# A change to a kernel

A Trainium2 kernel in Tile for eight cores. Each change is traced through the code before it is run; then its result is given, and at the end why.

## The inputs

From the reference program:

~~~python
D_MODEL = 1024
BATCH = 1
SEQ = 1024
DEPTH = 1
MIX_WIDTH = D_MODEL
CONV_WIDTH = MIX_WIDTH // 2
CONV_GROUPS = 8
CONV_GROUP_DIM = CONV_WIDTH // CONV_GROUPS
CONV_K = 3
SB_WIDTH = MIX_WIDTH - CONV_WIDTH
SB_HEADS = 8
SB_HEAD_DIM = SB_WIDTH // SB_HEADS
Q_BLOCK = 128
PROJ_WIDTH = 3 * CONV_WIDTH + 3 * SB_WIDTH
N_GROUPS = 4
EXPERTS_PER_GROUP = 8
N_EXPERTS = N_GROUPS * EXPERTS_PER_GROUP
TOP_K = 2
D_EXPERT = D_MODEL // 2
DISPATCH_BLOCK = 256
EPS = 1e-6
kernel_name = "hymba_conv_stickbreak_hiermoe"
_drawn_inputs = setup_float32
def setup_float32(seed: int = 0) -> dict:
    key = jax.random.key(0)
    ks = jax.random.split(key, 20)
    f32 = jnp.float32
    nrm = lambda k, shape, s: jax.random.normal(k, shape, f32) * s
    gain = lambda k, shape: 1.0 + 0.02 * jax.random.normal(k, shape, f32)
    return {
        "x": jax.random.normal(ks[0], (BATCH, SEQ, D_MODEL), f32),
        "norm_mix_w": gain(ks[1], (DEPTH, D_MODEL)),
        "w_in": nrm(ks[2], (DEPTH, D_MODEL, PROJ_WIDTH), D_MODEL ** -0.5),
        "conv_w": nrm(ks[3], (DEPTH, CONV_K, CONV_WIDTH), CONV_K ** -0.5),
        "q_norm_w": gain(ks[4], (DEPTH, SB_HEAD_DIM)),
        "k_norm_w": gain(ks[5], (DEPTH, SB_HEAD_DIM)),
        "group_norm_conv_w": gain(ks[6], (DEPTH, CONV_GROUPS, CONV_GROUP_DIM)),
        "group_norm_attn_w": gain(ks[7], (DEPTH, SB_HEADS, SB_HEAD_DIM)),
        "w_out": nrm(ks[8], (DEPTH, MIX_WIDTH, D_MODEL), MIX_WIDTH ** -0.5),
        "norm_ffn_w": gain(ks[9], (DEPTH, D_MODEL)),
        "w_group": nrm(ks[10], (DEPTH, D_MODEL, N_GROUPS), D_MODEL ** -0.5),
        "b_group": nrm(ks[11], (DEPTH, N_GROUPS), 0.01),
        "w_expert": nrm(ks[12], (DEPTH, D_MODEL, N_EXPERTS), D_MODEL ** -0.5),
        "b_expert": nrm(ks[13], (DEPTH, N_EXPERTS), 0.01),
        "w1": nrm(ks[14], (DEPTH, N_EXPERTS, D_MODEL, D_EXPERT), D_MODEL ** -0.5),
        "w3": nrm(ks[15], (DEPTH, N_EXPERTS, D_MODEL, D_EXPERT), D_MODEL ** -0.5),
        "w2": nrm(ks[16], (DEPTH, N_EXPERTS, D_EXPERT, D_MODEL), D_EXPERT ** -0.5),
    }
def setup_float32(seed=0):
    import zlib
    import numpy as np
    out = dict(_drawn_inputs(seed))
    spreads = {}
    factors = {'q_norm_w': 4.857,
     'k_norm_w': 4.541,
     'group_norm_conv_w': 3.256,
     'group_norm_attn_w': 3.355,
     'norm_ffn_w': 3.024,
     'b_group': 6.345,
     'b_expert': 5.432}
    for name, (base, spread) in spreads.items():
        noise = np.random.default_rng([zlib.crc32(name.encode()), seed]).standard_normal(out[name].shape)
        drawn = base * np.exp(spread * noise) if base else spread * noise
        out[name] = __import__('jax').numpy.asarray(drawn.astype(out[name].dtype))
    for name, factor in factors.items():
        out[name] = (out[name] * factor).astype(out[name].dtype)
    return out
def setup_inputs():
    return {k: jnp.asarray(v).astype(jnp.bfloat16) for k, v in setup_float32(0).items()}
~~~

## The kernel

This version passes the check below.

~~~python
import concourse.bass as bass
import concourse.tile as tile
from concourse import mybir
BF = mybir.dt.bfloat16
F32 = mybir.dt.float32
I32 = mybir.dt.int32
F16 = mybir.dt.float16
ALU = mybir.AluOpType
ACTF = mybir.ActivationFunctionType
AX = mybir.AxisListType
GROUPS = [list(range(8))]
EPS = 1e-6
C8 = ("core_a", "core_b", "hbm")
JT = 3
JC = JT * 128
def input_shard_spec():
    return {
        "conv_w": (None, None, C8),
        "group_norm_conv_w": (None, C8, None),
        "group_norm_attn_w": (None, C8, None),
        "w1": (None, C8, None, None),
        "w3": (None, C8, None, None),
        "w2": (None, ("core_a", "core_b"), None, "hbm"),
    }
def kernel(tc, ins, outs):
    nc = tc.nc
    out = outs[0]
    x = ins["x"][0]
    w_in = ins["w_in"][0]
    w_out = ins["w_out"][0]
    pid = nc.sync.partition_id()
    xh_dram = nc.dram_tensor("xh_all", [1024, 1024], BF)
    cpool_cm = tc.sbuf_pool(name="const", bufs=1)
    cp = cpool_cm.__enter__()
    wpool_cm = tc.sbuf_pool(name="weights", bufs=1)
    wp = wpool_cm.__enter__()
    front_cm = tc.sbuf_pool(name="front", bufs=1)
    fp = front_cm.__enter__()
    work_cm = tc.sbuf_pool(name="work", bufs=2)
    wk = work_cm.__enter__()
    win = fp.tile([128, 8, 384], BF, name="win")
    seg = [1536, 2048, 0, 512, 1024, 2560]
    w2t = wp.tile([128, 8, 4, 512], BF, name="w2t")
    w2f = w2t[:].rearrange("p e m f -> p (e m f)")
    xt = [w2f[:, i * 1024:(i + 1) * 1024] for i in range(8)]
    rows = cp.tile([24, 128], BF, name="rows")
    brow = cp.tile([1, 512], BF, name="brow")
    nc.sync.dma_start(out=xt[0], in_=x[0:128, :])
    for s, b in enumerate(seg):
        nc.sync.dma_start(
            out=win[:, :, s * 64:(s + 1) * 64],
            in_=w_in[:, bass.ds(pid * 64 + b, 64)].rearrange("(k p) c -> p k c", p=128),
        )
    nc.scalar.dma_start(out=rows[0:8, :], in_=ins["norm_mix_w"][0].rearrange("(k p) -> k p", p=128))
    nc.scalar.dma_start(out=rows[8:16, :], in_=ins["norm_ffn_w"][0].rearrange("(k p) -> k p", p=128))
    nc.scalar.dma_start(out=rows[16:17, 0:64], in_=ins["group_norm_conv_w"][0])
    nc.scalar.dma_start(out=rows[16:17, 64:128], in_=ins["group_norm_attn_w"][0])
    nc.scalar.dma_start(out=brow[0:1, 0:64], in_=ins["conv_w"][0, 1:2, :])
    nc.scalar.dma_start(out=brow[0:1, 64:128], in_=ins["conv_w"][0, 0:1, :])
    nc.scalar.dma_start(out=brow[0:1, 128:192], in_=ins["conv_w"][0, 2:3, :])
    nc.scalar.dma_start(out=brow[0:1, 192:256], in_=ins["q_norm_w"][:, :])
    nc.scalar.dma_start(out=brow[0:1, 256:320], in_=ins["k_norm_w"][:, :])
    nc.scalar.dma_start(out=brow[0:1, 320:324], in_=ins["b_group"][:, :])
    nc.scalar.dma_start(out=brow[0:1, 324:356], in_=ins["b_expert"][:, :])
    for i in range(1, 8):
        nc.sync.dma_start(out=xt[i], in_=x[i * 128:(i + 1) * 128, :])
    wout = wp.tile([128, 8, 1024], BF, name="wout")
    nc.sync.dma_start(out=wout[0:64], in_=w_out[0:512, :].rearrange("(c p) d -> p c d", p=64))
    nc.sync.dma_start(out=wout[64:128], in_=w_out[512:1024, :].rearrange("(c p) d -> p c d", p=64))
    wr = cp.tile([128, 8, 36], BF, name="wr")
    nc.scalar.dma_start(out=wr[:, :, 0:4], in_=ins["w_group"][0].rearrange("(k p) c -> p k c", p=128))
    nc.scalar.dma_start(out=wr[:, :, 4:36], in_=ins["w_expert"][0].rearrange("(k p) c -> p k c", p=128))
    xown = cp.tile([128, 1024], BF, name="xown")
    nc.sync.dma_start(out=xown[:], in_=x[bass.ds(pid * 128, 128), :])
    w1s, w3s, w2s = [], [], []
    w13 = wp.tile([128, 8, 8, 512], BF, name="w13")
    for e in range(4):
        a = w13[:, 2 * e]
        b = w13[:, 2 * e + 1]
        w1s.append(a)
        w3s.append(b)
        nc.sync.dma_start(out=a, in_=ins["w1"][0, e].rearrange("(k p) h -> p k h", p=128))
        nc.sync.dma_start(out=b, in_=ins["w3"][0, e].rearrange("(k p) h -> p k h", p=128))
    for e in range(4, 8):
        nc.sync.dma_start(out=w2t[:, e], in_=ins["w2"][0, e].rearrange("(k p) h -> p k h", p=128))
    pidv = nc.vector.partition_id()
    zb = cp.tile([128, 128], BF, name="zb")
    nc.gpsimd.memset(zb[:], 0.0)
    ob = cp.tile([128, 128], BF, name="ob")
    nc.gpsimd.memset(ob[:], 1.0)
    zf = cp.tile([128, 128], F32, name="zf")
    nc.gpsimd.memset(zf[:], 0.0)
    def diag(name, base, src, dt):
        t = cp.tile([128, 128], dt, name=name)
        nc.gpsimd.affine_select(out=t[:], in_=src[:], pattern=[[1, 128]], compare_op=ALU.not_equal,
                                fill=1.0, base=base, channel_multiplier=-1)
        return t
    identb = diag("identb", 0, zb, BF)
    identf = diag("identf", 0, zf, F32)
    S1 = diag("S1", -1, zb, BF)
    S2 = diag("S2", -2, zb, BF)
    E1 = diag("E1", 127, zb, BF)
    E2 = diag("E2", 126, zb, BF)
    maskb = cp.tile([128, 128], BF, name="maskb")
    nc.gpsimd.affine_select(out=maskb[:], in_=zb[:], pattern=[[-1, 128]], compare_op=ALU.is_gt,
                            fill=-30000.0, base=0, channel_multiplier=1)
    tri = cp.tile([128, 128], BF, name="tri")
    nc.gpsimd.affine_select(out=tri[:], in_=ob[:], pattern=[[1, 128]], compare_op=ALU.is_gt,
                            fill=0.0, base=0, channel_multiplier=-1)
    iota16 = cp.tile([128, JC], F16, name="iota16")
    nc.gpsimd.iota(iota16[:], pattern=[[1, JC]], base=0, channel_multiplier=0, allow_small_or_imprecise_dtypes=True)
    pidx = cp.tile([128, 1], F32, name="pidx")
    nc.gpsimd.iota(pidx[:], pattern=[[1, 1]], base=0, channel_multiplier=1, allow_small_or_imprecise_dtypes=True)
    tbase = cp.tile([128, 8], F32, name="tbase")
    nc.gpsimd.iota(tbase[:], pattern=[[128, 8]], base=0, channel_multiplier=0, allow_small_or_imprecise_dtypes=True)
    mhalf = cp.tile([128, 8], F32, name="mhalf")
    nc.gpsimd.memset(mhalf[:], -0.5)
    def rsq(dst, src):
        n = src.shape[-1]
        nc.gpsimd.tensor_tensor(out=dst, in0=src, in1=mhalf[:, 0:n], op=ALU.pow)
    ps_cm = tc.psum_pool(name="psA", bufs=1)
    pp = ps_cm.__enter__()
    vecs = cp.tile([128, 24], F32, name="vecs")
    pv = pp.tile([128, 512], F32, name="small", bufs=2)
    nc.tensor.matmul(pv[:, 0:17], rows[0:17, :], identb[0:17, 0:17], start=True, stop=True)
    nc.vector.tensor_copy(out=vecs[:, 0:17], in_=pv[:, 0:17])
    bc = cp.tile([128, 512], F32, name="bc")
    pb = pp.tile([128, 512], F32, name="small", bufs=2)
    nc.tensor.matmul(pb[:, 0:356], ob[0:1, :], brow[0:1, 0:356], start=True, stop=True)
    nc.vector.tensor_copy(out=bc[:, 0:356], in_=pb[:, 0:356])
    gqk = cp.tile([128, 64], F32, name="gqk")
    nc.vector.tensor_mul(out=gqk[:], in0=bc[:, 192:256], in1=bc[:, 256:320])
    w3c = bc[:, 0:192].rearrange("p (i c) -> p i c", i=3)
    gn = vecs[:, 16:17]
    Wh = fp.tile([128, 8, 384], BF, name="Wh")
    Wl = fp.tile([128, 8, 384], BF, name="Wl")
    for k in range(8):
        nc.scalar.activation(out=Wh[:, k], in_=win[:, k], func=ACTF.Copy, scale=vecs[:, k:k + 1])
        nc.vector.scalar_tensor_tensor(out=Wl[:, k], in0=win[:, k], scalar=vecs[:, k:k + 1], in1=Wh[:, k],
                                       op0=ALU.mult, op1=ALU.subtract)
    wrg = cp.tile([128, 8, 36], F32, name="wrg")
    for k in range(8):
        nc.gpsimd.tensor_scalar(out=wrg[:, k], in0=wr[:, k], scalar1=vecs[:, 8 + k:9 + k], scalar2=None, op0=ALU.mult)
    QKT = fp.tile([128, 8, 3, 128], BF, name="QKT")
    ytx = cp.tile([128, 8, 256], BF, name="ytx")
    yrx = cp.tile([128, 8, 256], BF, name="yrx")
    msx = fp.tile([128, 8], F32, name="msx")
    rstd = fp.tile([128, 8], F32, name="rstd")
    Ths, Tls, dvs, prs_, yns, scs = [], [], [], [], [], []
    W = [{} for _ in range(8)]
    def stats(lo, hi):
        for i in range(lo, hi):
            jx = wk.tile([128, 1024], BF, name="jx", bufs=1)
            nc.scalar.activation(out=jx[:], in_=xt[i], func=ACTF.Square, scale=1.0 / 32, accum_out=msx[:, i:i + 1])
        nc.gpsimd.tensor_scalar(out=msx[:, lo:hi], in0=msx[:, lo:hi], scalar1=EPS, scalar2=None, op0=ALU.add)
        rsq(rstd[:, lo:hi], msx[:, lo:hi])
    def a1(i):
        pT = pp.tile([128, 8, 128], BF, name="pT")
        for k in range(8):
            nc.tensor.transpose(pT[:, k], xt[i][:, k * 128:(k + 1) * 128], identb[:])
        xT = wk.tile([128, 8, 128], BF, name="xT")
        if i < 4:
            nc.vector.tensor_copy(out=xT[:], in_=pT[:])
        else:
            nc.scalar.copy(out=xT[:], in_=pT[:])
        W[i]["xT"] = xT
    def a2(i, l):
        if l == 0:
            W[i]["pj"] = pp.tile([128, 512], F32, name="pj", bufs=2)
        pj, xT = W[i]["pj"], W[i]["xT"]
        w = (Wh, Wl)[l]
        for k in range(8):
            nc.tensor.matmul(pj[:, 0:384], xT[:, k], w[:, k], start=(l == 0 and k == 0), stop=(l == 1 and k == 7))
        if l == 1:
            pr = wk.tile([128, 576], F32, name="pr", bufs=3)
            nc.scalar.activation(out=pr[:, 0:384], in_=pj[:, 0:384], func=ACTF.Copy, scale=rstd[:, i:i + 1])
            W[i]["pr"] = pr
    def b1(i):
        pr = W[i]["pr"]
        st = wk.tile([128, 2], F32, name="st")
        sq = wk.tile([128, 2, 64], F32, name="sq")
        for a in range(2):
            nc.vector.tensor_tensor_reduce(out=sq[:, a], in0=pr[:, a * 64:a * 64 + 64], in1=pr[:, a * 64:a * 64 + 64],
                                           scale=1.0 / 64, scalar=EPS, op0=ALU.mult, op1=ALU.add, accum_out=st[:, a:a + 1])
        rqk = wk.tile([128, 2], F32, name="rqk")
        rsq(rqk[:], st[:])
        W[i]["rqk"] = rqk
        u = wk.tile([128, 64], F32, name="u")
        nc.gpsimd.tensor_mul(out=u[:], in0=pr[:, 192:256], in1=pr[:, 256:320])
        W[i]["u"] = u
    def b2(i):
        pr, rqk, u = W[i]["pr"], W[i]["rqk"], W[i]["u"]
        kn = wk.tile([128, 64], F32, name="kn")
        nc.vector.scalar_tensor_tensor(out=kn[:], in0=pr[:, 64:128], scalar=rqk[:, 1:2], in1=gqk[:],
                                       op0=ALU.mult, op1=ALU.mult)
        qk = wk.tile([128, 3, 128], BF, name="qk")
        nc.vector.tensor_scalar(out=qk[:, 0, 0:64], in0=pr[:, 0:64], scalar1=rqk[:, 0:1], scalar2=None, op0=ALU.mult)
        nc.vector.scalar_tensor_tensor(out=qk[:, 0, 64:128], in0=pr[:, 0:64], scalar=rqk[:, 0:1], in1=qk[:, 0, 0:64],
                                       op0=ALU.mult, op1=ALU.subtract)
        knb = kn[:].unsqueeze(1).broadcast_to([128, 2, 64])
        nc.gpsimd.tensor_copy(out=qk[:, 1].rearrange("p (a d) -> p a d", a=2), in_=knb)
        nc.gpsimd.tensor_sub(out=qk[:, 2].rearrange("p (a d) -> p a d", a=2), in0=knb,
                             in1=qk[:, 1].rearrange("p (a d) -> p a d", a=2))
        W[i]["qk"] = qk
        nc.gpsimd.tensor_mul(out=pr[:, 384:576].rearrange("p (i c) -> p i c", i=3), in0=w3c,
                             in1=u[:].unsqueeze(1).broadcast_to([128, 3, 64]))
        Th = fp.tile([128, 192], BF, name=f"Th{i % 4}")
        Tl = fp.tile([128, 192], BF, name=f"Tl{i % 4}")
        nc.gpsimd.tensor_copy(out=Th[:], in_=pr[:, 320:512])
        W[i]["Th"], W[i]["Tl"] = Th, Tl
    def b2t(i):
        nc.vector.tensor_sub(out=W[i]["Tl"][:], in0=W[i]["pr"][:, 320:512], in1=W[i]["Th"][:])
    def b3q(i):
        qk = W[i]["qk"]
        pq = pp.tile([128, 3, 128], BF, name="small", bufs=2)
        for a in range(3):
            nc.tensor.transpose(pq[:, a], qk[:, a], identb[:])
        nc.scalar.copy(out=QKT[:, i], in_=pq[:])
    def b3s(i):
        Th, Tl = W[i]["Th"], W[i]["Tl"]
        sh = pp.tile([128, 128], F32, name="small", bufs=2)
        nc.tensor.matmul(sh[:], S1[:], Th[:, 0:128], start=True, stop=False)
        if i > 0:
            Ph, Pl = W[i - 1]["Th"], W[i - 1]["Tl"]
            nc.tensor.matmul(sh[:], E1[:], Ph[:, 0:128], start=False, stop=False)
            nc.tensor.matmul(sh[:], E1[:], Pl[:, 0:128], start=False, stop=False)
            nc.tensor.matmul(sh[:, 64:128], E2[:], Ph[:, 128:192], start=False, stop=False, skip_group_check=True)
            nc.tensor.matmul(sh[:, 64:128], E2[:], Pl[:, 128:192], start=False, stop=False, skip_group_check=True)
        nc.tensor.matmul(sh[:, 64:128], S2[:], Th[:, 128:192], start=False, stop=False, skip_group_check=True)
        nc.tensor.matmul(sh[:, 64:128], S2[:], Tl[:, 128:192], start=False, stop=False, skip_group_check=True)
        nc.tensor.matmul(sh[:], S1[:], Tl[:, 0:128], start=False, stop=True)
        W[i]["sh"] = sh
    def b4(i):
        pr, sh = W[i]["pr"], W[i]["sh"]
        dvf = wk.tile([128, 64], F32, name="dvf")
        nc.vector.tensor_sub(out=dvf[:], in0=sh[:, 0:64], in1=pr[:, 320:384])
        yn = wk.tile([128, 128], F32, name="yn", bufs=4)
        sc = wk.tile([128, 2], F32, name="sc", bufs=4)
        nc.vector.tensor_add(out=yn[:, 0:64], in0=sh[:, 64:128], in1=pr[:, 512:576])
        dv = fp.tile([128, 2, 64], BF, name=f"dv{i}")
        nc.gpsimd.tensor_copy(out=dv[:, 0], in_=dvf[:])
        nc.gpsimd.tensor_sub(out=dv[:, 1], in0=dvf[:], in1=dv[:, 0])
        nc.gpsimd.tensor_mul(out=yn[:, 0:64], in0=yn[:, 0:64], in1=pr[:, 128:192])
        W[i]["dv"], W[i]["yn"], W[i]["sc"] = dv, yn, sc
    def b5(i):
        yn, sc = W[i]["yn"], W[i]["sc"]
        sq3 = wk.tile([128, 64], F32, name="sq3")
        nc.vector.tensor_tensor_reduce(out=sq3[:], in0=yn[:, 0:64], in1=yn[:, 0:64], scale=1.0 / 64, scalar=EPS,
                                       op0=ALU.mult, op1=ALU.add, accum_out=sc[:, 0:1])
    def chunks(i):
        n = (i + 1) * 128
        return [(512, n), (0, 512)] if n > 512 else [(0, n)]
    def c1(i, c):
        w = W[i]
        n = (i + 1) * 128
        if c == 0:
            w["Pt"] = wk.tile([128, 1024], F32, name="Pt")
            w["hi"] = wk.tile([128, 1024], BF, name="hi")
            w["lo"] = wk.tile([128, 1024], BF, name="lo")
        if c >= len(chunks(i)):
            return
        lo_k, hi_k = chunks(i)[c]
        m = hi_k - lo_k
        ka, kb_ = lo_k // 128, hi_k // 128
        z = pp.tile([128, 512], F32, name="z") if c == 0 else pp.tile([128, 512], F32, name="pj", bufs=2)
        qs = QKT[:, i, 0]
        zz = z[:, 0:m].rearrange("p (t s) -> p t s", s=128)
        nc.tensor.matmul(zz, qs, QKT[:, ka:kb_, 1], start=True, stop=False)
        if hi_k == n:
            nc.tensor.matmul(z[:, m - 128:m], identb[:], maskb[:], start=False, stop=False, skip_group_check=True)
        nc.tensor.matmul(zz, qs, QKT[:, ka:kb_, 2], start=False, stop=True)
        kap = wk.tile([128, 512], F32, name="kap")
        nc.scalar.activation(out=kap[:, 0:m], in_=z[:, 0:m], func=ACTF.Sigmoid, scale=-0.125)
        w["kap%d" % c] = kap
    def c1s(i, c):
        if c >= len(chunks(i)):
            return
        lo_k, hi_k = chunks(i)[c]
        m = hi_k - lo_k
        Pt, kap = W[i]["Pt"], W[i]["kap%d" % c]
        init = 1.0 if c == 0 else Pt[:, hi_k:hi_k + 1]
        nc.vector.tensor_tensor_scan(out=Pt[:, lo_k:hi_k][:, ::-1], data0=kap[:, 0:m][:, ::-1],
                                     data1=kap[:, 0:m][:, ::-1], initial=init, op0=ALU.mult, op1=ALU.bypass)
    def c2(i, c):
        if c >= len(chunks(i)):
            return
        lo_k, hi_k = chunks(i)[c]
        m = hi_k - lo_k
        Pt, hi = W[i]["Pt"], W[i]["hi"]
        pt = pp.tile([128, 512], F32, name="pt" if c == 0 else "pT")
        for kb in range(m // 128):
            nc.tensor.transpose(pt[:, kb * 128:(kb + 1) * 128], Pt[:, lo_k + kb * 128:lo_k + (kb + 1) * 128], identf[:])
        nc.scalar.activation(out=hi[:, lo_k:hi_k], in_=pt[:, 0:m], func=ACTF.Copy, bias=-1.0)
        W[i]["pt%d" % c] = pt
    def c2l(i, c):
        if c >= len(chunks(i)):
            return
        lo_k, hi_k = chunks(i)[c]
        m = hi_k - lo_k
        hi, lo, pt = W[i]["hi"], W[i]["lo"], W[i]["pt%d" % c]
        nc.vector.scalar_tensor_tensor(out=lo[:, lo_k:hi_k], in0=pt[:, 0:m], scalar=1.0, in1=hi[:, lo_k:hi_k],
                                       op0=ALU.subtract, op1=ALU.subtract)
    def c3(i, c):
        if c >= len(chunks(i)):
            return
        if c == 0:
            W[i]["op"] = pp.tile([128, 192], F32, name="op")
            W[i]["done"] = 0
        hi, lo = W[i]["hi"], W[i]["lo"]
        o = W[i]["op"][:, 0:64]
        lo_k, hi_k = chunks(i)[c]
        for kb in range(lo_k // 128, hi_k // 128):
            hs_ = hi[:, kb * 128:(kb + 1) * 128]
            dv = W[kb]["dv"]
            nc.tensor.matmul(o, hs_, dv[:, 0], start=(W[i]["done"] == 0), stop=False)
            nc.tensor.matmul(o, hs_, dv[:, 1], start=False, stop=False)
            nc.tensor.matmul(o, lo[:, kb * 128:(kb + 1) * 128], dv[:, 0], start=False, stop=(W[i]["done"] == i))
            W[i]["done"] += 1
    def d1(i):
        yn, sc, op = W[i]["yn"], W[i]["sc"], W[i]["op"]
        nc.scalar.copy(out=yn[:, 64:128], in_=op[:, 0:64])
        jo = wk.tile([128, 64], F32, name="jo")
        nc.vector.tensor_tensor_reduce(out=jo[:], in0=yn[:, 64:128], in1=yn[:, 64:128], scale=1.0 / 64, scalar=EPS,
                                       op0=ALU.mult, op1=ALU.add, accum_out=sc[:, 1:2])
        rc = wk.tile([128, 2], F32, name="rc")
        rsq(rc[:], sc[:])
        W[i]["rc"] = rc
    def d1m(i):
        yn, rc = W[i]["yn"], W[i]["rc"]
        ynn = wk.tile([128, 128], F32, name="ynn")
        nc.vector.tensor_tensor(out=ynn[:].rearrange("p (a d) -> p a d", a=2), in0=yn[:].rearrange("p (a d) -> p a d", a=2),
                                in1=rc[:].unsqueeze(2).broadcast_to([128, 2, 64]), op=ALU.mult)
        W[i]["ynn"] = ynn
    def d2(i):
        py = W[i]["op"][:, 64:192]
        nc.tensor.transpose(py, W[i]["ynn"][:], identf[:])
        nc.scalar.activation(out=ytx[:, i, 0:128], in_=py, func=ACTF.Copy, scale=gn)
        nc.vector.scalar_tensor_tensor(out=ytx[:, i, 128:256], in0=py, scalar=gn, in1=ytx[:, i, 0:128],
                                       op0=ALU.mult, op1=ALU.subtract)
    EN = mybir.EngineType
    stats(0, 1)
    with tc.manual_schedule(engines={EN.PE, EN.Activation, EN.DVE, EN.Pool}):
        a1(0)
        stats(1, 2)
        def on(f, i, *r):
            if 0 <= i < 8:
                f(i, *r)
        for st_ in range(11):
            t, c, d = st_ - 1, st_ - 2, st_ - 3
            on(a2, st_, 0)
            on(b1, t)
            on(c1, c, 0)
            if d >= 0:
                c3(d, len(chunks(d)) - 1)
                d1(d)
            on(b2, t)
            on(b3q, t)
            on(c1s, c, 0)
            on(a2, st_, 1)
            on(a1, st_ + 1)
            on(c1, c, 1)
            on(b2t, t)
            on(b3s, t)
            on(b4, t)
            if st_ % 2 == 0 and st_ < 6:
                stats(st_ + 2, st_ + 4)
            on(d1m, d)
            on(c1s, c, 1)
            on(b5, t)
            on(c2, c, 0)
            on(c2l, c, 0)
            on(d2, d)
            if 0 <= c < 8 and len(chunks(c)) == 2:
                c3(c, 0)
            on(c2, c, 1)
            on(c2l, c, 1)
    ps_cm.__exit__(None, None, None)
    with tc.collective(replica_groups=GROUPS, shared_outs=[yrx[:]], sems=1) as cc:
        inc = cc.remote_dma_broadcast_einops(yrx[:], ytx[:], remote_sem=cc.sems[0], rearrange="R p S f -> S p R f")
        cc.wait_inc(cc.sems[0], inc, acquire=[yrx[:]])
    for e in (2, 3, 1, 0):
        nc.sync.dma_start(out=w2t[:, e], in_=ins["w2"][0, e].rearrange("(k p) h -> p k h", p=128))
    work_cm.__exit__(None, None, None)
    front_cm.__exit__(None, None, None)
    mid_cm = tc.sbuf_pool(name="mid", bufs=1)
    mp = mid_cm.__enter__()
    psb_cm = tc.psum_pool(name="psB", bufs=1)
    pq = psb_cm.__enter__()
    xp = pq.tile([128, 1024], F32, name="xp")
    for h in range(2):
        for r in range(8):
            for l in range(2):
                nc.tensor.matmul(xp[:, h * 512:(h + 1) * 512], yrx[:, r, l * 128:(l + 1) * 128],
                                 wout[:, r, h * 512:(h + 1) * 512], start=(r == 0 and l == 0), stop=(r == 7 and l == 1))
    X1A = mp.tile([128, 2112], F32, name="X1A")
    x1 = X1A[:, 0:1024]
    x1T = X1A[:, 1024:2048].rearrange("p (k t) -> p k t", k=8)
    ss2 = mp.tile([128, 2], F32, name="ss2")
    jk = mp.tile([128, 1024], BF, name="jk")
    pl = pq.tile([128, 36], F32, name="pl")
    for h in range(2):
        sl = slice(h * 512, (h + 1) * 512)
        nc.vector.tensor_add(out=x1[:, sl], in0=xp[:, sl], in1=xown[:, sl])
        nc.scalar.activation(out=jk[:, sl], in_=x1[:, sl], func=ACTF.Square, scale=1.0 / 32, accum_out=ss2[:, h:h + 1])
        pT2 = pq.tile([128, 4, 128], F32, name=f"pT2_{h}")
        for k in range(4):
            nc.tensor.transpose(pT2[:, k], x1[:, (4 * h + k) * 128:(4 * h + k + 1) * 128], identf[:])
        if h == 0:
            nc.vector.tensor_copy(out=x1T[:, 0:4], in_=pT2[:])
        else:
            nc.scalar.copy(out=x1T[:, 4:8], in_=pT2[:])
    for k in range(8):
        nc.tensor.matmul(pl[:], x1T[:, k], wrg[:, k], start=(k == 0), stop=(k == 7))
    ms2 = mp.tile([128, 1], F32, name="ms2")
    nc.vector.scalar_tensor_tensor(out=ms2[:], in0=ss2[:, 0:1], scalar=EPS, in1=ss2[:, 1:2], op0=ALU.add, op1=ALU.add)
    r2 = mp.tile([128, 1], F32, name="r2")
    rsq(r2[:], ms2[:])
    rms2 = mp.tile([128, 1], F32, name="rms2")
    nc.vector.reciprocal(out=rms2[:], in_=r2[:])
    xh = mp.tile([128, 1024], BF, name="xh")
    nc.vector.tensor_scalar(out=xh[:], in0=x1, scalar1=r2[:, 0:1], scalar2=None, op0=ALU.mult)
    with tc.collective(replica_groups=GROUPS, shared_outs=[xh_dram[:]], sems=1) as cc:
        inc = cc.remote_dma_broadcast_einops(xh_dram[:], xh[:], remote_sem=cc.sems[0], repeat="R p f -> S (R p) f")
        cc.wait_inc(cc.sems[0], inc, acquire=[xh_dram[:]])
    lg = mp.tile([128, 36], F32, name="lg")
    nc.vector.scalar_tensor_tensor(out=lg[:], in0=pl[:], scalar=r2[:, 0:1], in1=bc[:, 320:356], op0=ALU.mult, op1=ALU.add)
    gmx = mp.tile([128, 1], F32, name="gmx")
    nc.vector.tensor_reduce(out=gmx[:], in_=lg[:, 0:4], axis=AX.X, op=ALU.max)
    gs = mp.tile([128, 4], F32, name="gs")
    nc.vector.tensor_scalar(out=gs[:], in0=lg[:, 0:4], scalar1=gmx[:, 0:1], scalar2=None, op0=ALU.subtract)
    gmask = mp.tile([128, 4], F32, name="gmask")
    nc.vector.tensor_scalar(out=gmask[:], in0=gs[:], scalar1=0.0, scalar2=None, op0=ALU.is_ge)
    sg1 = mp.tile([128, 4], F32, name="sg1")
    nc.scalar.activation(out=sg1[:], in_=gs[:], func=ACTF.Sigmoid)
    sg2 = mp.tile([128, 4], F32, name="sg2")
    nc.scalar.activation(out=sg2[:], in_=gs[:], func=ACTF.Sigmoid, scale=-1.0)
    nc.vector.reciprocal(out=sg2[:], in_=sg2[:])
    gx = mp.tile([128, 4], F32, name="gx")
    gsum = mp.tile([128, 1], F32, name="gsum")
    nc.vector.tensor_tensor_reduce(out=gx[:], in0=sg1[:], in1=sg2[:], scale=1.0, scalar=0.0, op0=ALU.mult, op1=ALU.add,
                                   accum_out=gsum[:])
    pg = mp.tile([128, 1], F32, name="pg")
    nc.vector.reciprocal(out=pg[:], in_=gsum[:])
    gneg = mp.tile([128, 4], F32, name="gneg")
    nc.vector.tensor_scalar(out=gneg[:], in0=gmask[:], scalar1=1.0, scalar2=1e30, op0=ALU.subtract, op1=ALU.mult)
    elm = mp.tile([128, 4, 8], F32, name="elm")
    nc.vector.tensor_tensor(out=elm[:], in0=lg[:, 4:36].rearrange("p (g e) -> p g e", g=4),
                            in1=gneg[:].unsqueeze(2).broadcast_to([128, 4, 8]), op=ALU.add)
    mx8 = mp.tile([128, 8], F32, name="mx8")
    nc.vector.max(out=mx8[:], in_=elm[:].rearrange("p g e -> p (g e)"))
    vs = mp.tile([128, 1], F32, name="vs")
    nc.vector.scalar_tensor_tensor(out=vs[:], in0=mx8[:, 0:1], scalar=-1.0, in1=mx8[:, 1:2], op0=ALU.mult, op1=ALU.subtract)
    sel = mp.tile([128, 32], F32, name="sel")
    elf = elm[:].rearrange("p g e -> p (g e)")
    nc.vector.tensor_scalar(out=sel[:], in0=elf, scalar1=mx8[:, 1:2], scalar2=pg[:, 0:1], op0=ALU.is_ge, op1=ALU.mult)
    elc = mp.tile([128, 32], F32, name="elc")
    nc.vector.tensor_scalar(out=elc[:], in0=elf, scalar1=-1e4, scalar2=None, op0=ALU.max)
    ge = mp.tile([128, 32], F32, name="ge")
    nc.scalar.activation(out=ge[:], in_=elc[:], func=ACTF.Sigmoid, scale=2.0, bias=vs[:, 0:1])
    itx = mp.tile([128, 8, 8], F32, name="itx")
    irx = mp.tile([128, 8, 8], F32, name="irx")
    nc.vector.memset(itx[:], 0.0)
    nc.vector.tensor_tensor(out=itx[:, :, 0:4], in0=ge[:].rearrange("p (s e) -> p s e", s=8),
                            in1=sel[:].rearrange("p (s e) -> p s e", s=8), op=ALU.mult)
    nc.vector.tensor_copy(out=itx[:, :, 4:5].rearrange("p (g b) o -> p g (b o)", g=4),
                          in_=gmask[:].unsqueeze(2).broadcast_to([128, 4, 2]))
    nc.vector.tensor_copy(out=itx[:, :, 5:6].rearrange("p s o -> p (s o)"), in_=rms2[:, 0:1].broadcast_to([128, 8]))
    for s in range(1, 8, 2):
        nc.vector.memset(itx[:, s, 6:7], 1.0)
    with tc.collective(replica_groups=GROUPS, shared_outs=[irx[:]], sems=1) as cc:
        inc = cc.remote_dma_broadcast_einops(irx[:], itx[:], remote_sem=cc.sems[0], rearrange="R p S f -> S p R f")
        cc.wait_inc(cc.sems[0], inc, acquire=[irx[:]])
    info = mp.tile([128, 8, 8], F32, name="info")
    nc.vector.tensor_copy(out=info[:], in_=irx[:])
    mk = mp.tile([128, 8, 5], BF, name="mk")
    nc.vector.tensor_scalar(out=mk[:], in0=info[:, :, 0:5], scalar1=0.0, scalar2=None, op0=ALU.is_gt)
    ppos = pq.tile([128, 8, 5], F32, name="ppos")
    mkf = mk[:].rearrange("p t c -> p (t c)")
    nc.tensor.matmul(ppos[:].rearrange("p t c -> p (t c)"), zb[:], mkf, start=True, stop=False)
    for t in range(7):
        nc.tensor.matmul(ppos[:, t + 1:8, :], ob[:], mk[:, t:t + 1, :].broadcast_to([128, 7 - t, 5]),
                         start=False, stop=False, skip_group_check=True)
    nc.tensor.matmul(ppos[:].rearrange("p t c -> p (t c)"), tri[:], mkf, start=False, stop=True)
    pos = mp.tile([128, 8, 5], F32, name="pos")
    mneg = mp.tile([128, 8, 5], F32, name="mneg")
    nc.vector.tensor_scalar(out=mneg[:], in0=mk[:], scalar1=1.0, scalar2=-2000.0, op0=ALU.subtract, op1=ALU.mult)
    nc.vector.tensor_tensor(out=pos[:], in0=ppos[:], in1=mneg[:], op=ALU.add)
    tokc = mp.tile([128, 8, 2], BF, name="tokc")
    nc.gpsimd.tensor_copy(out=tokc[:, :, 0:1].rearrange("p t o -> p (t o)"), in_=tbase[:])
    nc.gpsimd.tensor_copy(out=tokc[:, :, 1:2].rearrange("p t o -> p (t o)"), in_=pidx[:, 0:1].broadcast_to([128, 8]))
    cols = mp.tile([128, 5, 8, 6], BF, name="cols")
    nc.gpsimd.tensor_copy(out=cols[:, :, :, 0:2], in_=tokc[:].unsqueeze(1).broadcast_to([128, 5, 8, 2]))
    for e in range(4):
        nc.vector.tensor_copy(out=cols[:, e, :, 2], in_=info[:, :, e])
        nc.vector.tensor_sub(out=cols[:, e, :, 3], in0=info[:, :, e], in1=cols[:, e, :, 2])
        nc.gpsimd.tensor_copy(out=cols[:, e, :, 4], in_=pos[:, :, 4])
        nc.gpsimd.tensor_sub(out=cols[:, e, :, 5], in0=pos[:, :, 4], in1=cols[:, e, :, 4])
    nc.gpsimd.memset(cols[:, 4, :, 2], 1.0)
    nc.gpsimd.tensor_copy(out=cols[:, 4, :, 4], in_=info[:, :, 5])
    nc.gpsimd.tensor_sub(out=cols[:, 4, :, 5], in0=info[:, :, 5], in1=cols[:, 4, :, 4])
    nc.gpsimd.memset(cols[:, 4, :, 3], 0.0)
    OHA = mp.tile([128, 4096 + 8 * JC], BF, name="OHA")
    OH = OHA[:, 0:4096].rearrange("p (e t s) -> p e t s", e=4, t=8)
    OHG = OHA[:, 4096:].rearrange("p (t s) -> p t s", t=8)
    for e in range(4):
        for t in range(8):
            nc.vector.tensor_scalar(out=OH[:, e, t], in0=iota16[:, 0:128], scalar1=pos[:, t, e:e + 1], scalar2=None, op0=ALU.is_equal)
    for t in range(8):
        nc.gpsimd.tensor_scalar(out=OHG[:, t], in0=iota16[:], scalar1=pos[:, t, 4:5], scalar2=None, op0=ALU.is_equal)
    meta = mp.tile([128, 4, 6], F32, name="meta")
    mi = mp.tile([128, 4], I32, name="mi")
    smeta = mp.tile([128, 4, 3], F32, name="smeta")
    Xg = [mp.tile([128, 1024], BF, name=f"Xg{e}") for e in range(4)]
    hx = [mp.tile([128, 516], BF, name=f"hx{e}") for e in range(4)]
    hr = [wout[:].rearrange("p c d -> p (c d)")[:, 0:4128].rearrange("p (r f) -> p r f", r=8),
          OHA[:, 0:4128].rearrange("p (r f) -> p r f", r=8)]
    hr.append(X1A[:, 0:2064].bitcast(BF).rearrange("p (r f) -> p r f", r=8))
    hr.append(mp.tile([128, 8, 516], BF, name="hr3")[:])
    hs = [mp.tile([128, 2, 516], BF, name=f"hs{e}") for e in range(4)]
    Wc = [mp.tile([128, JC], BF, name=f"Wc{e}") for e in range(8)]
    for e in range(4):
        pm = pq.tile([128, 6], F32, name="pm")
        for t in range(8):
            nc.tensor.matmul(pm[:], OH[:, e, t], cols[:, e, t], start=(t == 0), stop=(t == 7))
        nc.vector.tensor_copy(out=meta[:, e], in_=pm[:])
        nc.vector.tensor_tensor(out=smeta[:, e], in0=meta[:, e, 0:6:2], in1=meta[:, e, 1:6:2], op=ALU.add)
        nc.vector.tensor_copy(out=mi[:, e:e + 1], in_=smeta[:, e, 0:1])
        nc.gpsimd.indirect_dma_start(out=Xg[e][:], out_offset=None, in_=xh_dram[:],
                                     in_offset=bass.IndirectOffsetOnAxis(ap=mi[:, e:e + 1], axis=0),
                                     bounds_check=1023, oob_is_err=False)
        nc.vector.tensor_copy(out=hx[e][:, 512:516], in_=meta[:, e, 2:6])
    gm = mp.tile([128, JT, 6], F32, name="gm")
    gsm = mp.tile([128, JT, 3], F32, name="gsm")
    gi = mp.tile([128, JT], I32, name="gi")
    sidx = mp.tile([128, JT], I32, name="sidx")
    sidf = mp.tile([128, JT], F32, name="sidf")
    srx = mp.tile([128, 8, JT], I32, name="srx")
    gif = mp.tile([128, JT], F32, name="gif")
    xj = [mp.tile([128, 512], BF, name=f"xj{j}") for j in range(JT)]
    xh_half = xh_dram[:].rearrange("t (h f) -> (t h) f", h=2)
    for j in range(JT):
        pm = pq.tile([128, 6], F32, name="pm")
        for t in range(8):
            nc.tensor.matmul(pm[:], OHG[:, t, j * 128:(j + 1) * 128], cols[:, 4, t], start=(t == 0), stop=(t == 7))
        nc.vector.tensor_copy(out=gm[:, j], in_=pm[:])
        nc.vector.tensor_tensor(out=gsm[:, j], in0=gm[:, j, 0:6:2], in1=gm[:, j, 1:6:2], op=ALU.add)
        nc.vector.scalar_tensor_tensor(out=gif[:, j:j + 1], in0=gsm[:, j, 0:1], scalar=2.0, in1=info[:, 0, 6:7],
                                       op0=ALU.mult, op1=ALU.add)
        nc.vector.tensor_copy(out=gi[:, j:j + 1], in_=gif[:, j:j + 1])
        nc.vector.tensor_scalar(out=sidf[:, j:j + 1], in0=gsm[:, j, 1:2], scalar1=1.0, scalar2=-4096.0, op0=ALU.subtract, op1=ALU.mult)
        nc.vector.tensor_add(out=sidf[:, j:j + 1], in0=sidf[:, j:j + 1], in1=gsm[:, j, 0:1])
        nc.vector.tensor_copy(out=sidx[:, j:j + 1], in_=sidf[:, j:j + 1])
        nc.gpsimd.indirect_dma_start(out=xj[j][:], out_offset=None, in_=xh_half,
                                     in_offset=bass.IndirectOffsetOnAxis(ap=gi[:, j:j + 1], axis=0),
                                     bounds_check=2047, oob_is_err=False)
    with tc.collective(replica_groups=GROUPS, shared_outs=[srx[:]], sems=1) as cc:
        inc = cc.remote_dma_broadcast_einops(srx[:], sidx[:], remote_sem=cc.sems[0], repeat="R p f -> S p R f")
        cc.wait_inc(cc.sems[0], inc, acquire=[srx[:]])
    psb_cm.__exit__(None, None, None)
    ex_cm = tc.sbuf_pool(name="ex", bufs=2)
    ep = ex_cm.__enter__()
    psc_cm = tc.psum_pool(name="psC", bufs=1)
    pc = psc_cm.__enter__()
    gfb = vecs[:, 8:16].unsqueeze(2).broadcast_to([128, 8, 128])
    prx = w13[:, 0:3].rearrange("p j k h -> p j (k h)")
    prs = [prx[:, j].rearrange("p (r f) -> p r f", r=8) for j in range(JT)]
    w2b = [w2t[:, e] for e in range(8)]
    with tc.collective(replica_groups=GROUPS, shared_outs=hr, sems=4) as cc:
        for e in range(4):
            pg_ = pc.tile([128, 8, 128], BF, name="t")
            for k in range(8):
                nc.tensor.transpose(pg_[:, k], Xg[e][:, k * 128:(k + 1) * 128], identb[:])
            xgT = ep.tile([128, 8, 128], BF, name="xgT")
            nc.vector.tensor_tensor(out=xgT[:], in0=pg_[:], in1=gfb, op=ALU.mult)
            pa = pc.tile([128, 4, 128], F32, name="a")
            pb2 = pc.tile([128, 4, 128], F32, name="b")
            for w, ps in ((w1s[e], pa), (w3s[e], pb2)):
                for m in range(4):
                    for k in range(8):
                        nc.tensor.matmul(ps[:, m], w[:, k, m * 128:(m + 1) * 128], xgT[:, k], start=(k == 0), stop=(k == 7))
            sa = ep.tile([128, 4, 128], BF, name="sa")
            nc.scalar.activation(out=sa[:], in_=pa[:], func=ACTF.Silu)
            nc.vector.tensor_tensor(out=hx[e][:, 0:512].rearrange("p (m t) -> p m t", m=4), in0=sa[:], in1=pb2[:], op=ALU.mult)
            inc = cc.remote_dma_broadcast_einops(hr[e], hx[e][:], remote_sem=cc.sems[e], repeat="R p f -> S p R f")
            cc.wait_inc(cc.sems[e], inc, acquire=[hr[e]])
    pbuf = [mp.tile([128, 512], BF, name=f"pbuf{j}") for j in range(JT)]
    Ys = []
    pair0 = pidv // 2 * 2
    for e in range(4):
        nc.vector.tensor_copy(out=hs[e][:], in_=hr[e][:, bass.ds(pair0, 2), :])
        for s in range(2):
            sm = ep.tile([128, 2], F32, name="sm")
            nc.vector.tensor_tensor(out=sm[:], in0=hs[e][:, s, 512:516:2], in1=hs[e][:, s, 513:516:2], op=ALU.add)
            nc.vector.tensor_scalar(out=Wc[2 * e + s][:], in0=iota16[:], scalar1=sm[:, 1:2], scalar2=sm[:, 0:1],
                                    op0=ALU.is_equal, op1=ALU.mult)
            py = pc.tile([128, 512], F32, name="y", bufs=2)
            for m in range(4):
                nc.tensor.matmul(py[:], hs[e][:, s, m * 128:(m + 1) * 128], w2b[4 * s + e][:, m], start=(m == 0), stop=(m == 3))
            Y = Xg[e][:, s * 512:(s + 1) * 512]
            nc.scalar.copy(out=Y, in_=py[:])
            Ys.append(Y)
    out2 = out[0]
    prev = None
    with tc.collective(replica_groups=GROUPS, shared_outs=[t for t in prs], sems=JT) as cc:
        for j in range(JT):
            cmb = pc.tile([128, 512], F32, name="cmb", bufs=2)
            for q in range(8):
                nc.tensor.matmul(cmb[:], Wc[q][:, j * 128:(j + 1) * 128], Ys[q], start=(q == 0), stop=(q == 7))
            nc.vector.scalar_tensor_tensor(out=pbuf[j][:], in0=xj[j][:], scalar=gsm[:, j, 2:3], in1=cmb[:],
                                           op0=ALU.mult, op1=ALU.add)
            inc = cc.remote_dma_broadcast_einops(prs[j], pbuf[j][:], remote_sem=cc.sems[j], repeat="R p f -> S p R f")
            cc.wait_inc(cc.sems[j], inc, acquire=[prs[j]])
    ws = []
    for j in range(JT):
        for g in range(4):
            wi = nc.gpsimd.indirect_dma_start(out=out2, out_offset=bass.IndirectOffsetOnAxis(ap=srx[:, 2 * g, j:j + 1], axis=0),
                                              in_=prx[:, j, g * 1024:(g + 1) * 1024], in_offset=None, bounds_check=1023,
                                              oob_is_err=False)
            for p in ws:
                tc.declare_no_dep(wi.ins, p.ins, reason="the rows of two tiles are disjoint")
            ws.append(wi)
    for cm in (psc_cm, ex_cm, mid_cm, wpool_cm, cpool_cm):
        cm.__exit__(None, None, None)
~~~

## The check

Each version is built for the chip and then run in the instruction-level simulator with its race detector on. The run must end, and the outputs must be finite and agree with the reference within bounds. A version can fail by a data race, a semaphore race, a deadlock, NaN or inf, wrong values, a read of memory that it has not written, or a refusal by the build. The simulator fills memory that was never written with NaN and refuses most reads of bytes that still belong to an earlier tile. Tile gives a tile its slot at its first write; tiles of one tag take their slots in the order in which the code first writes them, while other ready work may be reordered; a deadlock over slots is found when the kernel is built.

## Change 1, to the kernel above

~~~diff
--- before.py
+++ after.py
@@ -121,11 +121,11 @@
     ps_cm = tc.psum_pool(name="psA", bufs=1)
     pp = ps_cm.__enter__()
     vecs = cp.tile([128, 24], F32, name="vecs")
-    pv = pp.tile([128, 512], F32, name="small", bufs=2)
+    pv = pp.tile([128, 512], F32, name="small")
     nc.tensor.matmul(pv[:, 0:17], rows[0:17, :], identb[0:17, 0:17], start=True, stop=True)
     nc.vector.tensor_copy(out=vecs[:, 0:17], in_=pv[:, 0:17])
     bc = cp.tile([128, 512], F32, name="bc")
-    pb = pp.tile([128, 512], F32, name="small", bufs=2)
+    pb = pp.tile([128, 512], F32, name="small")
     nc.tensor.matmul(pb[:, 0:356], ob[0:1, :], brow[0:1, 0:356], start=True, stop=True)
     nc.vector.tensor_copy(out=bc[:, 0:356], in_=pb[:, 0:356])
     gqk = cp.tile([128, 64], F32, name="gqk")
@@ -158,11 +158,8 @@
         pT = pp.tile([128, 8, 128], BF, name="pT")
         for k in range(8):
             nc.tensor.transpose(pT[:, k], xt[i][:, k * 128:(k + 1) * 128], identb[:])
-        xT = wk.tile([128, 8, 128], BF, name="xT")
-        if i < 4:
-            nc.vector.tensor_copy(out=xT[:], in_=pT[:])
-        else:
-            nc.scalar.copy(out=xT[:], in_=pT[:])
+        xT = wk.tile([128, 8, 128], BF, name="xT", bufs=3)
+        nc.vector.tensor_copy(out=xT[:], in_=pT[:])
         W[i]["xT"] = xT
     def a2(i, l):
         if l == 0:
@@ -212,13 +209,13 @@
         nc.vector.tensor_sub(out=W[i]["Tl"][:], in0=W[i]["pr"][:, 320:512], in1=W[i]["Th"][:])
     def b3q(i):
         qk = W[i]["qk"]
-        pq = pp.tile([128, 3, 128], BF, name="small", bufs=2)
+        pq = pp.tile([128, 3, 128], BF, name="small")
         for a in range(3):
             nc.tensor.transpose(pq[:, a], qk[:, a], identb[:])
         nc.scalar.copy(out=QKT[:, i], in_=pq[:])
     def b3s(i):
         Th, Tl = W[i]["Th"], W[i]["Tl"]
-        sh = pp.tile([128, 128], F32, name="small", bufs=2)
+        sh = pp.tile([128, 128], F32, name="small")
         nc.tensor.matmul(sh[:], S1[:], Th[:, 0:128], start=True, stop=False)
         if i > 0:
             Ph, Pl = W[i - 1]["Th"], W[i - 1]["Tl"]
@@ -234,35 +231,32 @@
         pr, sh = W[i]["pr"], W[i]["sh"]
         dvf = wk.tile([128, 64], F32, name="dvf")
         nc.vector.tensor_sub(out=dvf[:], in0=sh[:, 0:64], in1=pr[:, 320:384])
-        yn = wk.tile([128, 128], F32, name="yn", bufs=4)
-        sc = wk.tile([128, 2], F32, name="sc", bufs=4)
+        yn = wk.tile([128, 128], F32, name="yn", bufs=8)
+        sc = wk.tile([128, 2], F32, name="sc", bufs=8)
         nc.vector.tensor_add(out=yn[:, 0:64], in0=sh[:, 64:128], in1=pr[:, 512:576])
         dv = fp.tile([128, 2, 64], BF, name=f"dv{i}")
+        nc.gpsimd.tensor_mul(out=yn[:, 0:64], in0=yn[:, 0:64], in1=pr[:, 128:192])
         nc.gpsimd.tensor_copy(out=dv[:, 0], in_=dvf[:])
         nc.gpsimd.tensor_sub(out=dv[:, 1], in0=dvf[:], in1=dv[:, 0])
-        nc.gpsimd.tensor_mul(out=yn[:, 0:64], in0=yn[:, 0:64], in1=pr[:, 128:192])
         W[i]["dv"], W[i]["yn"], W[i]["sc"] = dv, yn, sc
     def b5(i):
         yn, sc = W[i]["yn"], W[i]["sc"]
         sq3 = wk.tile([128, 64], F32, name="sq3")
         nc.vector.tensor_tensor_reduce(out=sq3[:], in0=yn[:, 0:64], in1=yn[:, 0:64], scale=1.0 / 64, scalar=EPS,
                                        op0=ALU.mult, op1=ALU.add, accum_out=sc[:, 0:1])
-    def chunks(i):
+    units = []
+    for i in range(8):
         n = (i + 1) * 128
-        return [(512, n), (0, 512)] if n > 512 else [(0, n)]
-    def c1(i, c):
-        w = W[i]
+        units += [(i, 512, n), (i, 0, 512)] if n > 512 else [(i, 0, n)]
+    U = [{} for _ in units]
+    def c1(j):
+        if not 0 <= j < len(units):
+            return
+        i, lo_k, hi_k = units[j]
         n = (i + 1) * 128
-        if c == 0:
-            w["Pt"] = wk.tile([128, 1024], F32, name="Pt")
-            w["hi"] = wk.tile([128, 1024], BF, name="hi")
-            w["lo"] = wk.tile([128, 1024], BF, name="lo")
-        if c >= len(chunks(i)):
-            return
-        lo_k, hi_k = chunks(i)[c]
         m = hi_k - lo_k
         ka, kb_ = lo_k // 128, hi_k // 128
-        z = pp.tile([128, 512], F32, name="z") if c == 0 else pp.tile([128, 512], F32, name="pj", bufs=2)
+        z = pp.tile([128, 512], F32, name="z", bufs=2)
         qs = QKT[:, i, 0]
         zz = z[:, 0:m].rearrange("p (t s) -> p t s", s=128)
         nc.tensor.matmul(zz, qs, QKT[:, ka:kb_, 1], start=True, stop=False)
@@ -271,51 +265,58 @@
         nc.tensor.matmul(zz, qs, QKT[:, ka:kb_, 2], start=False, stop=True)
         kap = wk.tile([128, 512], F32, name="kap")
         nc.scalar.activation(out=kap[:, 0:m], in_=z[:, 0:m], func=ACTF.Sigmoid, scale=-0.125)
-        w["kap%d" % c] = kap
-    def c1s(i, c):
-        if c >= len(chunks(i)):
+        U[j]["kap"] = kap
+    def c1s(j):
+        if not 0 <= j < len(units):
             return
-        lo_k, hi_k = chunks(i)[c]
+        i, lo_k, hi_k = units[j]
         m = hi_k - lo_k
-        Pt, kap = W[i]["Pt"], W[i]["kap%d" % c]
-        init = 1.0 if c == 0 else Pt[:, hi_k:hi_k + 1]
-        nc.vector.tensor_tensor_scan(out=Pt[:, lo_k:hi_k][:, ::-1], data0=kap[:, 0:m][:, ::-1],
+        kap = U[j]["kap"]
+        Pt = wk.tile([128, 512], F32, name="Pt", bufs=3)
+        U[j]["Pt"] = Pt
+        init = 1.0 if hi_k == (i + 1) * 128 else U[j - 1]["Pt"][:, 0:1]
+        nc.vector.tensor_tensor_scan(out=Pt[:, 0:m][:, ::-1], data0=kap[:, 0:m][:, ::-1],
                                      data1=kap[:, 0:m][:, ::-1], initial=init, op0=ALU.mult, op1=ALU.bypass)
-    def c2(i, c):
-        if c >= len(chunks(i)):
+    def c2(j):
+        if not 0 <= j < len(units):
             return
-        lo_k, hi_k = chunks(i)[c]
+        i, lo_k, hi_k = units[j]
         m = hi_k - lo_k
-        Pt, hi = W[i]["Pt"], W[i]["hi"]
-        pt = pp.tile([128, 512], F32, name="pt" if c == 0 else "pT")
+        Pt = U[j]["Pt"]
+        hi = wk.tile([128, 512], BF, name="hi", bufs=3)
+        pt = pp.tile([128, 512], F32, name="pt")
         for kb in range(m // 128):
-            nc.tensor.transpose(pt[:, kb * 128:(kb + 1) * 128], Pt[:, lo_k + kb * 128:lo_k + (kb + 1) * 128], identf[:])
-        nc.scalar.activation(out=hi[:, lo_k:hi_k], in_=pt[:, 0:m], func=ACTF.Copy, bias=-1.0)
-        W[i]["pt%d" % c] = pt
-    def c2l(i, c):
-        if c >= len(chunks(i)):
+            nc.tensor.transpose(pt[:, kb * 128:(kb + 1) * 128], Pt[:, kb * 128:(kb + 1) * 128], identf[:])
+        nc.scalar.activation(out=hi[:, 0:m], in_=pt[:, 0:m], func=ACTF.Copy, bias=-1.0)
+        U[j]["pt"], U[j]["hi"] = pt, hi
+    def c2l(j):
+        if not 0 <= j < len(units):
             return
-        lo_k, hi_k = chunks(i)[c]
+        i, lo_k, hi_k = units[j]
         m = hi_k - lo_k
-        hi, lo, pt = W[i]["hi"], W[i]["lo"], W[i]["pt%d" % c]
-        nc.vector.scalar_tensor_tensor(out=lo[:, lo_k:hi_k], in0=pt[:, 0:m], scalar=1.0, in1=hi[:, lo_k:hi_k],
+        hi, pt = U[j]["hi"], U[j]["pt"]
+        lo = wk.tile([128, 512], BF, name="lo", bufs=3)
+        nc.vector.scalar_tensor_tensor(out=lo[:, 0:m], in0=pt[:, 0:m], scalar=1.0, in1=hi[:, 0:m],
                                        op0=ALU.subtract, op1=ALU.subtract)
-    def c3(i, c):
-        if c >= len(chunks(i)):
+        U[j]["lo"] = lo
+    def c3(j):
+        if not 0 <= j < len(units):
             return
-        if c == 0:
+        i, lo_k, hi_k = units[j]
+        if hi_k == (i + 1) * 128:
             W[i]["op"] = pp.tile([128, 192], F32, name="op")
             W[i]["done"] = 0
-        hi, lo = W[i]["hi"], W[i]["lo"]
+        hi, lo = U[j]["hi"], U[j]["lo"]
         o = W[i]["op"][:, 0:64]
-        lo_k, hi_k = chunks(i)[c]
-        for kb in range(lo_k // 128, hi_k // 128):
+        for kb in range((hi_k - lo_k) // 128):
             hs_ = hi[:, kb * 128:(kb + 1) * 128]
-            dv = W[kb]["dv"]
+            dv = W[lo_k // 128 + kb]["dv"]
             nc.tensor.matmul(o, hs_, dv[:, 0], start=(W[i]["done"] == 0), stop=False)
             nc.tensor.matmul(o, hs_, dv[:, 1], start=False, stop=False)
             nc.tensor.matmul(o, lo[:, kb * 128:(kb + 1) * 128], dv[:, 0], start=False, stop=(W[i]["done"] == i))
             W[i]["done"] += 1
+    def last_tile(j):
+        return units[j][0] if 0 <= j < len(units) and units[j][1] == 0 else -1
     def d1(i):
         yn, sc, op = W[i]["yn"], W[i]["sc"], W[i]["op"]
         nc.scalar.copy(out=yn[:, 64:128], in_=op[:, 0:64])
@@ -338,42 +339,71 @@
         nc.vector.scalar_tensor_tensor(out=ytx[:, i, 128:256], in0=py, scalar=gn, in1=ytx[:, i, 0:128],
                                        op0=ALU.mult, op1=ALU.subtract)
     EN = mybir.EngineType
-    stats(0, 1)
+    stats(0, 2)
+    warm = pp.tile([128, 512], F32, name="pj", bufs=2)
     with tc.manual_schedule(engines={EN.PE, EN.Activation, EN.DVE, EN.Pool}):
+        for _ in range(60):
+            nc.tensor.matmul(warm[:, 0:128], zb[:], zb[:], start=True, stop=True)
         a1(0)
-        stats(1, 2)
+        a1(1)
         def on(f, i, *r):
             if 0 <= i < 8:
                 f(i, *r)
-        for st_ in range(11):
-            t, c, d = st_ - 1, st_ - 2, st_ - 3
-            on(a2, st_, 0)
+        pend = []
+        def slot_x(j):
+            c1(j + 1)
+            c2(j - 1)
+            c1s(j)
+        def slot_y(j):
+            c2l(j - 1)
+            if pend:
+                i = pend.pop(0)
+                d1m(i)
+                d2(i)
+            c3(j - 2)
+            i = last_tile(j - 2)
+            if i >= 0:
+                d1(i)
+                pend.append(i)
+        slots = {2: [-1], 3: [0], 4: [1], 5: [2], 6: [3, 4], 7: [5, 6]}
+        for s_ in range(8):
+            t = s_ - 1
+            sl = slots.get(s_, [])
+            a2(s_, 0)
             on(b1, t)
-            on(c1, c, 0)
-            if d >= 0:
-                c3(d, len(chunks(d)) - 1)
-                d1(d)
+            if sl:
+                slot_x(sl[0])
             on(b2, t)
+            a2(s_, 1)
+            if s_ % 2 == 0 and s_ < 6:
+                stats(s_ + 2, s_ + 4)
+            on(a1, s_ + 2)
+            if sl:
+                slot_y(sl[0])
             on(b3q, t)
-            on(c1s, c, 0)
-            on(a2, st_, 1)
-            on(a1, st_ + 1)
-            on(c1, c, 1)
             on(b2t, t)
             on(b3s, t)
             on(b4, t)
-            if st_ % 2 == 0 and st_ < 6:
-                stats(st_ + 2, st_ + 4)
-            on(d1m, d)
-            on(c1s, c, 1)
+            if len(sl) > 1:
+                slot_x(sl[1])
+                slot_y(sl[1])
             on(b5, t)
-            on(c2, c, 0)
-            on(c2l, c, 0)
-            on(d2, d)
-            if 0 <= c < 8 and len(chunks(c)) == 2:
-                c3(c, 0)
-            on(c2, c, 1)
-            on(c2l, c, 1)
+        b1(7)
+        slot_x(7)
+        b2(7)
+        b2t(7)
+        slot_y(7)
+        b3q(7)
+        b3s(7)
+        b4(7)
+        b5(7)
+        for j in range(8, 14):
+            slot_x(j)
+            slot_y(j)
+        while pend:
+            i = pend.pop(0)
+            d1m(i)
+            d2(i)
     ps_cm.__exit__(None, None, None)
     with tc.collective(replica_groups=GROUPS, shared_outs=[yrx[:]], sems=1) as cc:
         inc = cc.remote_dma_broadcast_einops(yrx[:], ytx[:], remote_sem=cc.sems[0], rearrange="R p S f -> S p R f")
~~~

### Trace

1. Hunks in order.
 - `pv`, `pb`: tag "small" of psA drops `bufs=2` and falls to the pool's 1.
 - `a1`: xT gets 3 slots, and its PSUM copy is always on VectorE.
 - `b3q`, `b3s`: "small" also at one slot.
 - `b4`: yn and sc get 8 slots; the Pool multiply of yn moves ahead of the dv ops.
 - `chunks` becomes a flat `units` list with `U[j]`. Tag z gets 2 banks, no longer borrowing "pj". Pt, hi and lo become 512-wide with 3 slots. pt no longer borrows "pT".
 - Driver: `stats(0, 2)`, a `warm` tile on "pj" with 60 matmuls, a second early `a1`, and a new slot-based order with a tail.

2. PSUM banks in psA. small 1, pT 1 (8*128*2 = 2048 B), pj 2, z 2, pt 1, op 1. The sum is 8 banks of 8. Every "small" site was altered, so no site asks for two. It fits.

3. SBUF. xT +2048, yn +2048, sc +128, Pt 8192 to 6144, hi and lo 4096 to 3072 each: net +128 B. Totals: const 19840, weights 114688, front 29760, work 42176 (jx 2048, xT 6144, pr 6912, yn 4096, kap 4096, Pt 6144, hi and lo 6144, the rest 6592). The sum is 206464 against about 212992 usable. The margin is about 6.4 KiB.

4. Does one "small" slot deadlock in a fixed order? pv is written, then read by the vecs copy; pb follows and is read by the bc copy. At s=1, `b3q(0)` transposes and `nc.scalar.copy(out=QKT[:, i], in_=pq[:])` reads; `b3s(0)` then takes the bank, and `b4(0)` reads sh with two VectorE ops. At s=2 `b3q(1)` follows in text. Each release lies earlier in program order than the next first write. PE waits for `b2t`, which VectorE meets before `b4`. No cycle there.

5. Units. i=0..3 give (0,0,128), (1,0,256), (2,0,384), (3,0,512); i=4 gives (4,512,640), (4,0,512); and so on to (7,512,1024), (7,0,512). That is 12 units, indices 0 to 11. The driver reaches slot 13, where `c3(11)` runs; c1(14), c2(12) and c2l(12) fall to the bounds test.

6. Is QKT written before each c1? s=2 runs slot -1: c1(0), tile 0, with b3q(0) done at s=1. s=3: c1(1), b3q(1) at s=2. s=5: c1(3), b3q(3) at s=4. s=6: slot 3 runs c1(4), tile 4, and b3q(4) was at s=5. s=7: slot 5 runs c1(6), tile 5, b3q(5) at s=6. Tail: slot 7 runs c1(8), tile 6, b3q(6) at s=7; slot 9 runs c1(10), tile 7, after `b3q(7)`. All sources exist.

7. Rotation within a slot j.
 - kap(j+1) takes the slot of kap(j-1), last read by c1s(j-1) in the slot before; c1s(j) still finds kap(j) in the other.
 - z has two banks, each read by its sigmoid at once.
 - pt(j-1) follows pt(j-2), whose last reader c2l(j-2) is in slot_y(j-1).
 - Pt(j) replaces Pt(j-3), read by c2(j-3) in slot j-2 and by c1s(j-2).
 - hi(j-1) and lo(j-1) replace those of j-4, read by c3(j-4) in slot_y(j-2).

 Every reader precedes its replacer in text.

8. Is the scan carry still right? `init = 1.0 if hi_k == (i + 1) * 128 else U[j - 1]["Pt"][:, 0:1]`. For unit 5, U[4]'s Pt covers keys 512..639 and is scanned backwards, so column 0 is key 512: the old `Pt[:, 512]`. Unit 11 takes column 0 of unit 10, also key 512. Unit 3 has hi_k 512 = n and starts from 1.0. The value is the same product. The carry is a same-engine read after write on a tracked tile, and Tile places the semaphore.

9. Is c3 indexed right? Unit 4: one block, dv index 512//128+0 = 4, done 0, start. Unit 5: kb 0..3, done 1..4, and stop at done == 4 == i. Unit 10 covers dv 4..7 and unit 11 dv 0..3 with done reaching 7. dv timing: at s=7, slot 6 runs c3(4), which needs dv4 from b4(4) at s=5. Tail c3(10) runs in slot 12, after `b4(7)`. c2 and c2l write exactly 0:m, and c3 reads (hi_k-lo_k)//128 blocks of it, so no unwritten columns are read.

10. One op bank. `slot_y` pops pend and runs `d1m(i)`, `d2(i)` before `c3(j - 2)` first-writes a new op tile. Tile 0: c3(0) and d1(0) at slot 2; slot 3 does d2(0), then c3(1) allocates. Tiles 3 and 4: c3(3) and d1(3) in slot 5, then d2(3) in slot 6 before c3(4); c3(5) in slot 7 ends tile 4. At most one entry is pending, and the tail loop drains tile 7. The PSUM page of the Trainium skill says `first_mm` clears bits over the bank and not its data; d2's transpose comes after o has stopped, so no open sum in that bank is lost. The two-slot accumulations of pj and op are interleaved only with writes to other banks.

11. Inputs of d1. `rsq(rc[:], sc[:])` needs both sc columns. d1(0) is at s=5 and b5(0) at s=1; d1(4) is in slot_y(7), b5(4) at s=5; d1(7) comes after `b5(7)`. Eight yn and sc slots mean none is reused. The `b4` reorder keeps yn add, then Pool multiply, then b5; dv reads only dvf.

12. Projection side. a1(0), a1(1), then a1(s+2) after a2(s,1): a1(3) at s=1 reuses xT slot 0, freed by a2(0,1). a1(7) runs at s=5. stats(2,4) at s=0, (4,6) at s=2 and (6,8) at s=4 precede a2(2,1), a2(4,1) and a2(6,1). pr has three slots, and pr(i) ends in b4(i) at s=i+1, before a2(i+3,1).

13. `warm`: zb is set by memset and both operands are bf16 in SBUF. It holds one pj slot, a2(0,0) takes the other, and a2(1,0) takes the first after the last warm matmul on the same engine. Nothing reads warm. VectorE's read of pT as bf16 is legal by the PSUM page, which allows any dtype for reads.

14. Engine cycles. Inside the fixed order, every data edge and slot release found in steps 4 to 13 points backward in text, so four in-order queues cannot close a loop. `stats(0, 2)` before the block reads only xt, msx and mhalf. The later phases keep their lines; `ytx[:, i]` is filled for i 0..7 by d2 before the broadcast. `sl` is rebound later before its use.

15. Weighing: no fault was found. The riskiest new access is the carry from `U[j - 1]["Pt"][:, 0:1]`, closed by `Pt = wk.tile([128, 512], F32, name="Pt", bufs=3)`, which keeps Pt(j-1) alive while Pt(j) is written; next is the single op bank, closed by the pop ahead of `c3(j - 2)`. The forecast is a pass, with a rule of the builder about the never-read `warm` tile as the remaining doubt.

Verdict before the run: it passes the check (chance of passing: 88 in 100).

### Result

The version passed the check.

## Why change 1 passed

A near version deadlocked:

~~~text
concourse.bass_interp.DeadlockException: Deadlock detected!
Tile yn_802 (needed by I-804, InstTensorTensor from kernel.py::236) is waiting for a slot of tag 'yn' (without tag= or offset=, a tile's tag is its name) of pool 'work' (bufs=4); all of that tag's slots are held by yn_438, yn_525, yn_608, yn_703.
If the tiles on a line above must be live at the same time, raise bufs= for their tag or give some of them another tag.
Core 0, ins I-806, InstTensorTensor from kernel.py::238 deadlocked waiting for instruction I-804, InstTensorTensor from kernel.py::236 to complete in instruction I-806
[cut]
~~~

From that version to this one:

~~~diff
--- before.py
+++ after.py
@@ -232,6 +232,6 @@
         dvf = wk.tile([128, 64], F32, name="dvf")
         nc.vector.tensor_sub(out=dvf[:], in0=sh[:, 0:64], in1=pr[:, 320:384])
-        yn = wk.tile([128, 128], F32, name="yn", bufs=4)
-        sc = wk.tile([128, 2], F32, name="sc", bufs=4)
+        yn = wk.tile([128, 128], F32, name="yn", bufs=8)
+        sc = wk.tile([128, 2], F32, name="sc", bufs=8)
         nc.vector.tensor_add(out=yn[:, 0:64], in0=sh[:, 64:128], in1=pr[:, 512:576])
         dv = fp.tile([128, 2, 64], BF, name=f"dv{i}")
~~~

The place that could most easily have broken is the life of `yn`. `b4(i)` first-writes it at s=i+1 (for tile 7, in the tail), and its last reader, `d1m(i)`, now comes much later. `d1(0)` is in `slot_y(2)` at s=5 and appends tile 0 to `pend`; `d1m(0)` runs only when `slot_y(3)` pops it, at s=6. But `b4(4)`, also at s=5, writes the fifth `yn`.

With `bufs=4` that write needs tile 0's slot. Both it and `d1m(0)` are VectorE instructions inside `tc.manual_schedule`, so the write stands in front of the reader that would free the slot. The near version's message fits: `yn_802` waits while `yn_438`, `yn_525`, `yn_608` and `yn_703` hold all slots, likely tiles 0 to 3. I-806, likely the Pool multiply of `yn`, waits on I-804. The message's printed part does not name `d1m(0)`; that comes from the code.

`name="yn", bufs=8` gives every tile its own slot, so no `yn` write waits. Counted by the code, the peak is five: before `b4(5)` tile 0 is released and tiles 1 to 5 are live. That a tile takes its slot at its first write is stated under "The check"; that the fixed order cannot step past the waiting write is inferred from `tc.manual_schedule` and fits the message.

On a chip. No chip run of this version is shown, and a pass in the simulator leaves that open.

The trace in hindsight. Step 11 decided it: "Eight yn and sc slots mean none is reused" closes the wait that stopped the near version, and step 14 draws the no-cycle conclusion from such closings. The trace did not count how many `yn` slots the new order needs, which is five, so it did not show that four would deadlock. For `sc` four would seem enough: `b5(4)` follows `d1(0)`'s `rsq(rc[:], sc[:])` within s=5 (not run). The pass settles step 15's doubt about the never-read `warm` tile for the build and simulator, and shows that the pools summed in step 3 fit.

To carry over. When a reordering inside a manual schedule delays a tile's last reader, count how many tiles of its tag are live at once in program order, each from its own first write up to its last access, read or write, and compare the peak with `bufs`; here `yn` reached five.
